# A change to a kernel

A Trainium2 kernel in raw Bass. Each change is traced through the code before it is run; then its result is given, and at the end why.

## The inputs

From the reference program:

~~~python
D_MODEL = 1024
BATCH = 1
SEQ = 256
DEPTH = 1
HEAD_DIM = 64
GRID_W = 64
NA_HEADS = 8
NA_WIN_ROWS = 8
NA_WIN_COLS = 16
NA_QCOL_BLOCK = 16
NA_KCOL_BLOCK = NA_QCOL_BLOCK + NA_WIN_COLS
DIL_CONFIGS = ((128, 1), (512, 4), (2048, 16))
DIL_HEADS_PER_GROUP = 4
DIL_N_GROUPS = len(DIL_CONFIGS)
DIL_QBLOCK = 64
ROT_DIM = HEAD_DIM // 4
ROPE_THETA = 500000.0
NA_WIDTH = NA_HEADS * HEAD_DIM
DIL_WIDTH = DIL_N_GROUPS * DIL_HEADS_PER_GROUP * HEAD_DIM
DIL_OUT_WIDTH = DIL_HEADS_PER_GROUP * HEAD_DIM
IN_WIDTH = 3 * NA_WIDTH + 3 * DIL_WIDTH + 2 * D_MODEL
PEER_HEADS = 8
PEER_NKEYS = 128
PEER_NEXPERTS = PEER_NKEYS * PEER_NKEYS
PEER_QDIM = 256
PEER_TOPK = 16
PEER_CHUNK = 256
PLE_DIM = 256
RMS_EPS = 1e-6
N_META = 16
EPS = 1e-6
SB_HEADS = 8
SB_HEAD_DIM = D_MODEL // 16
SB_WIDTH = SB_HEADS * SB_HEAD_DIM
SB_BLOCK = 128
GLA_HEADS = 4
GLA_DV = D_MODEL // 8
GLA_DK = GLA_DV // 2
GLA_WIDTH = GLA_HEADS * GLA_DV
GLA_KW = GLA_HEADS * GLA_DK
GLA_GATE_RANK = 16
def setup_inputs(seed=0):
    out = dict(first_inputs(seed))
    for name, value in second_inputs(seed + 1).items():
        if name != "x":
            out[name + "_2"] = value
    return out
def setup_inputs(seed=0):
    import zlib
    import numpy as np
    out = dict(_drawn_inputs(seed))
    spreads = {}
    factors = {'qk_norm_dil': 2.736,
     'norm_ple': 3.172,
     'b_gate_up_2': 2.716,
     'sb_norm_g_2': 9.507,
     'gla_norm_g_2': 16.177,
     'norm2_g_2': 9.083,
     'norm_f_g_2': 8.279}
    for name, (base, spread) in spreads.items():
        noise = np.random.default_rng([zlib.crc32(name.encode()), seed]).standard_normal(out[name].shape)
        drawn = base * np.exp(spread * noise) if base else spread * noise
        out[name] = jnp.asarray(drawn.astype(out[name].dtype))
    for name, factor in factors.items():
        out[name] = (out[name] * factor).astype(out[name].dtype)
    return out
~~~

## The kernel

This version passes the check below. Parts that the changes do not touch are left out, as marked.

~~~python
from contextlib import ExitStack
import numpy as np
import concourse.bass as bass
from concourse import mybir
F32 = mybir.dt.float32
U32 = mybir.dt.uint32
ALU = mybir.AluOpType
ACT = mybir.ActivationFunctionType
AX = mybir.AxisListType
P = 128
D = 1024
DC = D // P
TILES = 2
SEQ = TILES * P
EPS = 1e-6
NEG = -1e30
META = 16
HEAD = 64
# ... lines 19 to 21 left out
GRID_W, GRID_ROWS = 64, SEQ // 64
NA_WIN_ROWS, NA_WIN_COLS = 8, 16
# ... lines 24 to 29 left out
GLA_HEADS, GLA_DK, GLA_DV = 4, 64, 128
RANK = 16
GLA_TAU = 16.0
LEVELS = 8
INTER, LAST = LEVELS, LEVELS + 1
# ... lines 35 to 45 left out
BANKS = 5
OUT_BANK = BANKS
# ... lines 48 to 70 left out
    for level in range(1, LEVELS):
# ... lines 72 to 101 left out
def build(nc, a, out):
    ctx = ExitStack()
    with ctx:
# ... lines 105 to 107 left out
        def sem(name):
            if name not in sems:
                sems[name] = ctx.enter_context(nc.semaphore(name))
            return sems[name]
        ring = sb("ring", [RING, 2 * D])
        wring = sb("wring", [WSLOTS, UNIT])
        work = sb("work", [7168])
        pick_tmp = sb("pick_tmp", [13 * PAIR_HEADS * TOPK + 1024 + PAIR_HEADS])
        query2T = sb("query2T", [PEER_HEADS, P])
        X = sb("X", [TILES, D])
# ... lines 118 to 123 left out
        sbk = sb("sbk", [4, META + SEQ])
        sbv = sb("sbv", [3, 512])
        gv = sb("gv", [512])
# ... lines 127 to 143 left out
        arec = sb("arec", [16])
# ... lines 145 to 152 left out
        def cut(base, at, *shape):
            n = int(np.prod(shape))
            v = base[:, at:at + n]
            if len(shape) == 2:
                v = v.rearrange("p (a b) -> p a b", a=shape[0])
            if len(shape) == 3:
                v = v.rearrange("p (a b c) -> p a b c", a=shape[0], b=shape[1])
            return v
# ... lines 161 to 177 left out
        at = len(tk) * PAIR_HEADS * TOPK
# ... lines 179 to 181 left out
        keys_gone = cut(pick_tmp, at, 2 * PAIR_HEADS, KEYS)
        onehot = cut(pick_tmp, at, 2, PAIR_HEADS * TOPK * TOPK)
        ple_gate = cut(work, 0, D)
        sb_log = cut(work, 0, 3, 512)
        sb_tmp = cut(work, 1536, 2, 512)
        sb_a = cut(work, 2560, 3, 512)
        sbq = cut(work, 4096, 4, P)
        gqT = cut(work, 4608, 2, P)
        gkT = cut(work, 4864, 2, META + P)
        lg = cut(work, 5152, 256)
        lrT = cut(work, 5408, META + P)
        silu = cut(work, 5552, 512)
        lg_m = cut(work, 6064, 256)
        klast = cut(work, 6320, 2, P)
        klm = cut(work, 6576, 2, META)
        gvm = cut(work, 6608, 512)
        expd = cut(work, 0, (LEVELS + 2) * P)
# ... lines 199 to 204 stand in the diff
        job = {}
        turns = {"short": 0, "out": 0}
        def place(name):
            assert name not in job, name
            if name[0] in ("stick_o", "gla_o"):
                b, turn = OUT_BANK, turns["out"]
# ... lines 211 to 215 left out
            return bank[b]
        def filled(eng, name):
            b, turn = job[name]
            eng.wait_ge(sem(f"bank_filled{b}"), turn + 1)
            return bank[b]
        def drained(eng, name):
            b, turn = job[name]
            eng.wait_ge(sem(f"bank_drained{b}"), turn + 1)
# ... lines 224 to 227 left out
        NORMS = ["mix0", "mix1", "meta", "ffn0", "ffn1", "ple0", "n10", "n20", "ple1", "n11", "n21", "f0", "f1"]
        norm_no = {n: i for i, n in enumerate(NORMS)}
        GAIN_COL = {"mix": 0, "meta": 2, "ple": 1, "n1": 2}
        GAIN_ROW = {"ffn": 0, "n2": 1, "f": 2}
        def norm_place(name):
            if name == "meta":
                return None, meta_x[0:META, :], meta_h[0:META, :], slice(0, META), META
            t = int(name[-1])
            return t, X[:, t, :], hn[:, t, :], slice(META + t * P, META + (t + 1) * P), P
        X_STATE = {"ffn0": 1, "ffn1": 2, "ple0": 3, "n10": 4, "n20": 5, "ple1": 6, "n11": 7, "n21": 8,
                   "f0": 9, "f1": 10}
# ... lines 239 to 250 stand in the diff
                PLAN[phase].setdefault(turn, []).extend(names)
        plan(0, {g - 1: [("query1", g)] for g in range(1, PICKS)})
        for g in range(1, PICKS):
            plan(0, {2 * g - 1: [("pick_keys", 0, g)], 2 * g: [("pick", 0, g)]})
        for g in range(PICKS):
            plan(0, {2 * g + 7: [("pick_keys", 1, g)], 2 * g + 8: [("pick", 1, g)]})
        plan(1, block2_steps(0))
        plan(2, block2_steps(1))
# ... lines 259 to 265 stand in the diff
                yield [], 0, turns_at[0]
            for k, turn in enumerate(turns_at):
                yield PLAN[phase][turn], turn, turns_at[k + 1] if k + 1 < len(turns_at) else ITERS
        block = ctx.enter_context(nc.Block())
        @block.tensor
        def _(pe):
# ... lines 272 to 279 left out
            def open_bank(name):
                b = place(name)
                n, turn = job[name]
                if turn:
                    pe.wait_ge(sem(f"bank_drained{n}"), turn)
                return b
            def fill(ins, name):
                ins.then_inc(sem(f"bank_filled{job[name][0]}"), 1)
# ... lines 288 to 296 left out
            def norm(name):
                _, _, rows, _, n = norm_place(name)
                pe.wait_ge(sem("rows_normed"), norm_no[name] + 1)
                turn_rows(name, rows, n)
# ... lines 301 to 325 left out
            for t in range(TILES):
                drained(pe, (f"mix{t}", 1))
# ... lines 328 to 340 left out
            for t in range(TILES):
                drained(pe, (("qkT", t), 4))
            for t in range(TILES):
# ... lines 344 to 358 left out
                def weigh(u):
# ... lines 360 to 362 left out
                    drained(pe, (("probT", t, u), 0 if u < 4 else 1))
                    if n in (0, 8):
                        drained(pe, ("in", 7, 1))
# ... lines 366 to 389 left out
            for t in range(TILES):
                drained(pe, (("attnT", t), 1))
# ... lines 392 to 413 left out
            for t in range(TILES):
                drained(pe, (("mergedT", t), 1))
# ... lines 416 to 428 left out
            for t in range(TILES):
                drained(pe, (f"ffn{t}", 1))
            def query1(g):
                for h in (2 * g, 2 * g + 1):
                    fill(to_cols(open_bank(("query1", h)), unit(), both), ("query1", h))
                drained(pe, ("query1", 2 * g + 1))
                key_scores(0, g)
            def key_scores(phase, g):
                t = PHASE_TILE[phase]
                for half in range(2):
                    b = open_bank(("key", phase, g, half))
# ... lines 440 to 447 left out
                    fill(ins, ("key", phase, g, half))
            def pick_keys(phase, g):
                if phase >= 2 and g == 0:
                    drained(pe, ("query2", phase - 2, 1))
                if phase:
# ... lines 453 to 461 stand in the diff
                for u in range(2):
                    ins = to_rows(b, 256 * u, unit(), tile_cols[t], first=True)
                fill(ins, name)
            def ple_up(t):
                w = unit().rearrange("p (c n) -> p c n", c=2)
                for half in range(2):
                    b = open_bank(("ple", t, half))
# ... lines 469 to 471 left out
                        if c == 0 and half == 0:
                            begun(ins)
# ... lines 474 to 482 stand in the diff
            def sbq_(t):
                b = open_bank(("sbq", t))
                for i in range(2):
                    ins = to_cols(b, unit(), tile_cols[t], at=2 * P * i)
                fill(ins, ("sbq", t))
            def low_rank(t):
                kc = block2_cols(t)
                b = open_bank(("lr", t))
                for c in range(DC):
                    ins = nc.tensor.matmul(b[0:RANK, 0:kc.stop - kc.start], w_lr[:, c, :], hT[:, c, kc], start=(c == 0), stop=(c == DC - 1))
                fill(ins, ("lr", t))
            def gla_keys(t):
                fill(to_cols(open_bank(("gk", t)), unit(), block2_cols(t)), ("gk", t))
                fill(to_cols(open_bank(("gq", t)), unit(), tile_cols[t]), ("gq", t))
            def gate_up(t):
                drained(pe, ("lr", t))
                b = open_bank(("z", t))
# ... lines 500 to 521 left out
            def gr(t):
# ... lines 523 to 526 left out
            def stick_scores(t, hg):
                if hg == 0:
                    drained(pe, ("sbq", t))
                    drained(pe, ("sbk", t, 1))
                    drained(pe, ("sbv", t))
                    if t == 0:
                        drained(pe, ("sbv", "meta"))
# ... lines 534 to 540 left out
            def stick_sums(t, hg):
                kbs = key_blocks(t)
                for k, (cols, _, n) in reversed(list(enumerate(kbs))):
# ... lines 544 to 549 left out
                    for i in range(4):
                        e = HEAD * hg
                        nc.tensor.matmul(b[0:n, i * P:(i + 1) * P], sbk[e:e + HEAD, i, cols],
                                         sbq[e:e + HEAD, i, :], start=False, stop=False)
                    ins = nc.tensor.matmul(b[0:n, :], cst("later", n)[:, 0:n], sb_log[0:n, k, :], start=False, stop=True)
                    fill(ins, ("stick_w", t, hg, k))
                out_bank = open_bank(("stick_o", t)) if hg == 0 else bank[OUT_BANK]
                for k in range(len(kbs)):
                    drained(pe, ("stick_w", t, hg, k))
                for i in range(4):
                    h = 2 * i + hg
                    for k, (_, vi, n) in enumerate(kbs):
                        ins = nc.tensor.matmul(out_bank[:, h * HEAD:(h + 1) * HEAD], sb_a[0:n, k, i * P:(i + 1) * P],
                                               sbv[0:n, vi, h * HEAD:(h + 1) * HEAD],
                                               start=(k == 0), stop=(k == len(kbs) - 1))
                if hg == 0:
                    ins.then_inc(sem("stick_half"), 1)
# ... lines 567 to 573 stand in the diff
                    b = open_bank("decay_meta")
                    for dt in range(2):
                        ins = nc.tensor.matmul(b[:, dt * META:(dt + 1) * META], lg_m[0:META, dt * P:(dt + 1) * P],
                                               cst("decay_meta", META), start=True, stop=True)
                    fill(ins, "decay_meta")
                    pe.wait_ge(sem("key_meta"), 1)
                    b = open_bank("klast_meta")
                    for dt in range(2):
                        ins = nc.tensor.transpose(b[0:META, dt * P:(dt + 1) * P], klm[:, dt, :], ident)
                    fill(ins, "klast_meta")
                    drained(pe, "klast_meta")
                    b = open_bank("state_meta")
                    for h in range(GLA_HEADS):
# ... lines 587 to 602 stand in the diff
                    fill(nc.tensor.transpose(b[:, 0:P], gla_k[:, LEVELS, :], ident), ("klast", t, dt))
                for h in (2 * dt, 2 * dt + 1):
                    e = HEAD * (h % 2)
                    for half in range(2):
                        b = open_bank(("gla_a", t, h, half))
                        for i in range(4):
                            level = 4 * half + i
# ... lines 610 to 626 stand in the diff
                    b = open_bank("state0")
                    for h in range(GLA_HEADS):
# ... lines 629 to 635 stand in the diff
            def out2(t, half):
                name = ("out2", half, t)
                b = open_bank(name)
# ... lines 639 to 657 stand in the diff
                        STEPS[name](*where)
            for phase in range(PHASES):
                tile = PHASE_TILE[phase]
# ... lines 661 to 663 left out
                for half in range(2):
                    nc.tensor.matmul(acc[:, half, :], ident, X[:, tile, half * 512:(half + 1) * 512], start=True, stop=False)
# ... lines 666 to 679 left out
        def _(pool):
# ... lines 681 to 705 left out
        def _(sp):
            sp.dma_start(X[:, 0, :], a["x"][0:P, :]).then_inc(sem("x_in"), 16)
            sp.dma_start(X[:, 1, :], a["x"][P:SEQ, :]).then_inc(sem("x_in"), 16)
# ... lines 709 to 729 left out
        def _(act):
            own = [0]
            def step(ins):
                ins.then_inc(sem("act_step"), 1)
                own[0] += 1
                act.wait_ge(sem("act_step"), own[0])
            def drain(ins, name):
                s, _ = drain_sem(name)
# ... lines 738 to 741 left out
            act.dma_start(meta_x[0:META, :], a["meta"]).then_inc(sem("meta_in"), 16)
# ... lines 743 to 750 left out
            def inv_rms(v, width, last=None):
                step(nc.scalar.activation(v, v, ACT.Ln, scale=1.0 / width, bias=EPS))
# ... lines 753 to 755 left out
                else:
                    step(ins)
            def norm(name):
                _, x, rows, cols, n = norm_place(name)
                k = norm_no[name]
                if name in X_STATE:
                    act.wait_ge(sem("x_ready"), X_STATE[name])
                elif name == "meta":
                    act.wait_ge(sem("meta_in"), 16)
                else:
                    act.wait_ge(sem("x_in"), 32)
# ... lines 767 to 774 stand in the diff
                    n = min(4, chunks - 4 * half)
                    drain(nc.scalar.copy(hT[:, 4 * half:4 * half + n, cols],
                                         b[:, 0:n * P].rearrange("p (c t) -> p c t", c=n)), (name, half))
            tile_cols = [slice(META + t * P, META + (t + 1) * P) for t in range(TILES)]
            for name in ("mix0", "mix1", "meta"):
                norm(name)
            for blk in range(12):
                for t in range(TILES):
                    if blk < 5:
# ... lines 784 to 786 left out
                        step(nc.scalar.activation(sq, b[:, :], ACT.Square))
# ... lines 788 to 799 left out
            for t in range(TILES):
                for u in range(8):
# ... lines 802 to 804 left out
                    if u < 4:
                        for i in range(2):
# ... lines 807 to 809 left out
                            if i == 0:
                                step(ins)
# ... lines 812 to 820 left out
                        drain(nc.scalar.copy(probT[:, n % 2, 512 * half:512 * half + w], b[:, 0:w]), (("probT", t, u), half))
            for t in range(TILES):
# ... lines 823 to 830 stand in the diff
            next_gain(1, "ffn1")
            def query1(g):
                for h in (2 * g, 2 * g + 1):
                    b = filled(act, ("query1", h))
                    drain(nc.scalar.copy(qpT[:, 2 * h:2 * h + 2, :], b[:, :].rearrange("p (c t) -> p c t", c=2)), ("query1", h))
            def pick(phase, g):
                act.wait_ge(sem("top_shifted"), PICKS * phase + g + 1)
# ... lines 838 to 845 stand in the diff
            def log_sigmoid(name, rows, dst, signal):
                b = filled(act, name)
# ... lines 848 to 855 stand in the diff
                at, n = new_cols(t)
                for i in range(2):
                    b = filled(act, ("sbk", t, i))
                    drain(nc.scalar.copy(sbk[:, 2 * i:2 * i + 2, at:at + n],
                                         b[:, 0:2 * n].rearrange("p (c t) -> p c t", c=2)), ("sbk", t, i))
            def sbq_(t):
                b = filled(act, ("sbq", t))
                drain(nc.scalar.mul(sbq, b[:, :].rearrange("p (c t) -> p c t", c=4), HEAD ** -0.5), ("sbq", t))
            def low_rank(t):
                _, n = new_cols(t)
# ... lines 866 to 868 left out
            def gla_keys(t):
                _, n = new_cols(t)
                b = filled(act, ("gk", t))
                drain(nc.scalar.copy(gkT[:, :, META + P - n:META + P], b[:, 0:2 * n].rearrange("p (c t) -> p c t", c=2)), ("gk", t))
                b = filled(act, ("gq", t))
                drain(nc.scalar.mul(gqT, b[:, 0:2 * P].rearrange("p (c t) -> p c t", c=2), GLA_DK ** -0.5), ("gq", t))
            def gate_up(t):
# ... lines 876 to 878 left out
            def token_rows(name, t, dst, dst_meta):
                b = filled(act, (name, t))
                drain(nc.scalar.copy(dst, b[:, :]), (name, t))
                if t == 0:
                    b = filled(act, (name, "meta"))
                    drain(nc.scalar.copy(dst_meta, b[0:META, :]), (name, "meta"))
# ... lines 885 to 888 left out
            def gr(t):
                b = filled(act, ("gr", t))
                nc.scalar.activation(silu, b[:, :], ACT.Sigmoid).then_inc(sem("gr_sigmoid"), 1)
            def stick_scores(t, hg):
                nkb = t + 2
                for k in reversed(range(nkb)):
# ... lines 895 to 899 left out
                    step(nc.scalar.activation(tmp, b[0:n, :], ACT.Abs))
                    step(nc.scalar.activation(tmp, tmp, ACT.Exp, scale=-1.0))
                    nc.scalar.activation(tmp, tmp, ACT.Ln, bias=1.0).then_inc(sem("stick_soft"), 1)
            def stick_sums(t, hg):
# ... lines 904 to 909 left out
            def gla_start(t):
                if t == 0:
                    b = filled(act, "decay_meta")
# ... lines 913 to 925 stand in the diff
                        filled(act, "state_meta")
                    drain(nc.scalar.copy(klast[:, dt, :], b[:, 0:P]), ("klast", t, dt))
            def head_norms(t):
# ... lines 929 to 949 stand in the diff
                        STEPS[name](*where)
            for phase in range(PHASES):
# ... lines 952 to 957 left out
            norm("f1")
        @block.vector
        def _(dve):
            own = [0]
            def step(ins):
                ins.then_inc(sem("dve_step"), 1)
                own[0] += 1
                dve.wait_ge(sem("dve_step"), own[0])
# ... lines 966 to 969 left out
            def norm(name):
                _, x, rows, cols, n = norm_place(name)
                k = norm_no[name]
                dve.wait_ge(sem("inv_rms"), k + 1)
                kind = name if name == "meta" else name[:-1]
                if kind in GAIN_ROW:
                    if kind == "ffn":
                        dve.wait_ge(sem("small_in"), SMALL_IN)
                    else:
                        dve.wait_ge(sem("next_gain_in"), 16 * GAIN_ROW[kind])
                    ins = nc.vector.scalar_tensor_tensor(out=rows, in0=x, scalar=stat[0:n, k:k + 1],
                                                         in1=gain[:, 0, :], op0=ALU.mult, op1=ALU.mult)
# ... lines 982 to 987 stand in the diff
                for half in range(2):
                    b = filled(dve, (name, half))
                    drain(nc.vector.tensor_tensor(hT[:, 4 * half:4 * half + 4, cols],
                                                  b[:, 0:4 * n].rearrange("p (c t) -> p c t", c=4),
                                                  g[:, 4 * half:4 * half + 4].unsqueeze(2).to_broadcast([P, 4, n]), ALU.mult), (name, half))
# ... lines 993 to 998 stand in the diff
            for blk in range(8):
                for t in range(TILES):
                    if blk < 5:
                        b_, turn = job[("in", blk, t)]
                        dve.wait_ge(sem(f"bank_drained{b_}"), turn + 1)
                        nc.vector.tensor_reduce(hstat[:, t, 8 * blk:8 * blk + 8], sq.rearrange("p (h d) -> p h d", d=HEAD),
                                                AX.X, ALU.add).then_inc(sem("squares_summed"), 1)
# ... lines 1006 to 1009 left out
            for t in range(TILES):
                dve.wait_ge(sem("qk_inv_rms"), t + 1)
                r = raw[:, t, :].rearrange("p (h d) -> p h d", d=HEAD)
                step(nc.vector.tensor_tensor(r, r, hstat[:, t, :].unsqueeze(2).to_broadcast([P, QK_HEADS, HEAD]), ALU.mult))
# ... lines 1014 to 1026 left out
                nc.vector.tensor_tensor(x2, p[2], p[3], ALU.add).then_inc(sem("qk_ready"), 1)
            for t in range(TILES):
                for u in range(8):
# ... lines 1030 to 1034 left out
                    if u < 4:
# ... lines 1036 to 1041 left out
                        nc.vector.tensor_reduce(m, pv, AX.X, ALU.max, negate=True).then_inc(sem("score_max"), 1)
                    else:
# ... lines 1044 to 1049 left out
                        nc.vector.tensor_reduce(m[:, 0:1], p, AX.X, ALU.max, negate=True).then_inc(sem("score_max"), 1)
# ... lines 1051 to 1059 left out
            for half in range(2):
                c = slice(512 * half, 512 * half + 512)
                for t in range(TILES):
                    b = filled(dve, ("na", half, t))
                    drain(nc.vector.tensor_tensor(hn[:, t, c], sig[:, t, c], b[:, :], ALU.mult), ("na", half, t))
            for half in range(2):
                c = slice(512 * half, 512 * half + 512)
                for t in range(TILES):
                    b = filled(dve, ("dil", half, t))
                    g = sig[:, t, D + 512 * half:D + 512 * half + 512]
                    drain(nc.vector.tensor_tensor(g, g, b[:, :], ALU.mult), ("dil", half, t))
# ... lines 1071 to 1073 left out
            for half in range(2):
                for t in range(TILES):
                    c = slice(512 * half, 512 * half + 512)
                    b = filled(dve, ("out1", half, t))
                    drain(nc.vector.tensor_tensor(X[:, t, c], X[:, t, c], b[:, :], ALU.add), ("out1", half, t))
                    if half:
                        nc.vector.tensor_copy(amax[:, 12:13], X[:, t, 0:1]).then_inc(sem("x_ready"), 1)
            norm("ffn0")
            norm("ffn1")
            def mark(ins):
                ins.then_inc(sem("dve_step"), 1)
                own[0] += 1
                return own[0]
# ... lines 1087 to 1109 left out
            def pick_keys(phase, g):
# ... lines 1111 to 1116 left out
            def pick(phase, g):
# ... lines 1118 to 1137 left out
                n = [mark(nc.vector.tensor_tensor(o3[k], flat_of(u32[place_]).unsqueeze(2).to_broadcast(wide),
                                                  cst("iota").unsqueeze(1).to_broadcast(wide), ALU.is_equal))
                     for k, (place_, _, _) in enumerate(chosen)]
                for k, (_, keys, _) in enumerate(chosen):
                    after(n[k])
                    n[k] = mark(nc.vector.tensor_tensor(o[k], o[k], tk[keys].unsqueeze(2).to_broadcast([P, PAIR_HEADS, TOPK, TOPK]), ALU.mult))
                for k, (_, _, dst) in enumerate(chosen):
                    after(n[k])
                    n[k] = mark(nc.vector.tensor_reduce(flat_of(tk[dst]), o3[k], AX.X, ALU.add))
# ... lines 1147 to 1149 left out
                n = mark(nc.vector.scalar_tensor_tensor(out=pairs_of(eidx[:, t, here]), in0=tk["ia"], scalar=float(KEYS), in1=tk["ib"],
                                                        op0=ALU.mult, op1=ALU.add))
                dve.wait_ge(sem("top_exp"), PICKS * phase + g + 1)
                step(nc.vector.tensor_reduce(top_sum, tk["exp"], AX.X, ALU.add))
                step(nc.vector.reciprocal(top_sum, top_sum))
                nc.vector.tensor_tensor(pairs_of(gates[:, t, here]), tk["exp"],
                                        top_sum.unsqueeze(2).to_broadcast([P, PAIR_HEADS, TOPK]), ALU.mult).then_inc(sem("experts_picked"), 1)
# ... lines 1157 to 1164 stand in the diff
                    drained(dve, ("ple_gate", t, half))
# ... lines 1166 to 1173 stand in the diff
                drain(nc.vector.scalar_tensor_tensor(out=dst, in0=z[0:rows, 0:256], scalar=0.0, in1=dst, op0=ALU.min, op1=ALU.subtract), name)
                nc.vector.tensor_scalar(dst, dst, 1.0 / GLA_TAU, None, ALU.mult).then_inc(sem(signal), 1)
            def low_rank(t):
                dve.wait_ge(sem("x_ready"), X_STATE[f"n1{t}"])
                nc.vector.memset(lrT[0:32, :], 1.0).then_inc(sem("ones_set"), 1)
            def gate_up(t):
                dve.wait_ge(sem("log_gate"), t + 1)
                log_sigmoid(("z", t), P, lg, "log_decay")
# ... lines 1182 to 1184 left out
            def gr(t):
                dve.wait_ge(sem("gr_sigmoid"), t + 1)
                b, _ = job[("gr", t)]
                drain(nc.vector.tensor_tensor(silu, silu, bank[b][:, :], ALU.mult), ("gr", t))
            def stick_scores(t, hg):
                nkb = t + 2
                for k in reversed(range(nkb)):
# ... lines 1192 to 1198 left out
                    drain(nc.vector.scalar_tensor_tensor(out=lv, in0=b[0:n, :], scalar=0.0, in1=tmp, op0=ALU.max, op1=ALU.add), ("stick_z", t, hg, k))
# ... lines 1200 to 1206 left out
            def stick_sums(t, hg):
# ... lines 1208 to 1212 left out
            def gla_start(t):
                if t == 0:
                    drained(dve, "decay_meta")
                    nc.vector.tensor_tensor(klm, klm, gkT[:, :, 0:META], ALU.mult).then_inc(sem("key_meta"), 1)
                    b = filled(dve, "state_meta")
                    for h in range(GLA_HEADS):
                        e = HEAD * (h % 2)
                        ins = nc.vector.tensor_copy(state[e:e + HEAD, h // 2, :], b[e:e + HEAD, h * P:(h + 1) * P])
                        if h < GLA_HEADS - 1:
# ... lines 1222 to 1248 stand in the diff
                    b = filled(dve, "state0")
                    for h in range(GLA_HEADS):
                        e = HEAD * (h % 2)
                        ins = nc.vector.scalar_tensor_tensor(out=state[e:e + HEAD, h // 2, :], in0=state[e:e + HEAD, h // 2, :],
                                                             scalar=arec[e:e + HEAD, h // 2:h // 2 + 1], in1=b[e:e + HEAD, h * P:(h + 1) * P],
                                                             op0=ALU.mult, op1=ALU.add)
                        if h < GLA_HEADS - 1:
# ... lines 1256 to 1262 stand in the diff
                    ins = nc.vector.tensor_reduce(hstat[:, k, 0:heads], sq2.rearrange("p (h d) -> p h d", h=heads), AX.X, ALU.add)
                    if k == 0:
                        step(ins)
                    else:
                        ins.then_inc(sem("mix_squares"), 1)
                dve.wait_ge(sem("mix_inv_rms"), t + 1)
                for k, (heads, w) in enumerate(((SB_HEADS, HEAD), (GLA_HEADS, GLA_DV))):
                    o = hn[:, t, 512 * k:512 * k + 512]
                    ov = o.rearrange("p (h d) -> p h d", h=heads)
                    step(nc.vector.tensor_tensor(ov, ov, hstat[:, k, 0:heads].unsqueeze(2).to_broadcast([P, heads, w]), ALU.mult))
                    step(nc.vector.tensor_tensor(o, o, head_gain[:, k, :], ALU.mult))
                o = hn[:, t, 512:D]
                nc.vector.tensor_tensor(o, o, silu, ALU.mult).then_inc(sem("mixed"), 1)
            def out2(t, half):
                c = slice(512 * half, 512 * half + 512)
                name = ("out2", half, t)
                b = filled(dve, name)
# ... lines 1280 to 1292 stand in the diff
                        STEPS[name](*where)
            for phase in range(PHASES):
                t = PHASE_TILE[phase]
                for steps, lo, hi in segments(phase):
                    background(steps)
                    with dve.Fori(lo, hi) as i:
                        it = i + phase * ITERS
                        for s in range(RING):
                            dve.wait_ge(sem(f"row_in{s}"), (it + 1) * 16)
                            u = ring[:, s, 0:D]
                            nc.vector.tensor_tensor_reduce(out=u, in0=u, in1=hn[:, t, :], scale=1.0, scalar=0.0, op0=ALU.mult, op1=ALU.add,
                                                           accum_out=dot[:, s:s + 1]).then_inc(sem("dots"), 1)
                            dve.wait_ge(sem("gelu"), it * RING + s + 1)
                            nc.vector.tensor_scalar(diag[:, s, :], ident, act_dot[:, s:s + 1], gates[:, t, bass.ds(i * RING + s, 1)],
                                                    ALU.mult, ALU.mult).then_inc(sem("diag_ready"), 1)
                dve.wait_ge(sem("peer_sum"), phase + 1)
                nc.vector.tensor_copy(X[:, t, :].rearrange("p (h d) -> p h d", h=2), acc[:, :, :]).then_inc(sem("x_ready"), 1)
# ... lines 1310 to 1316 left out
def layout(i):
# ... lines 1318 to 1332 left out
    cols = np.clip(np.arange(GRID_W)[None, None] - qc[:, None, None] + NA_WIN_COLS - 1, 0, 2 * NA_WIN_COLS - 2)
# ... lines 1334 to 1366 left out
~~~

## The check

Each version is built for the chip and then run in the instruction-level simulator with its race detector on. The run must end, and the outputs must be finite and agree with the reference within bounds. A version can fail by a data race, a semaphore race, a deadlock, NaN or inf, wrong values, a read of memory that it has not written, or a refusal by the build. The simulator fills memory that was never written with NaN and refuses most reads of bytes that still belong to an earlier tile. The race detector takes semaphore waits and drains, with what follows from them, as order. Queue order serves between TensorE's matmuls and transposes, except in the row-tile case below; on another engine it does not order a compute instruction's write after an earlier compute instruction's read, whatever the distance. It also counts as data races, when nothing orders them, two engines on one PSUM bank and 32-partition quadrant, reads included; two matmuls from different row tiles of one tiling mode into one bank and quadrant; and two Pool instructions in which different Q7 cores both read or both write the same 16 partitions, the cores being counted from each operand's start partition. A wait on an engine's compute instruction covers its earlier compute instructions. Most reads of SBUF or PSUM bytes last written under another tensor's name are refused, padding included.

## Change 1, to the kernel above

~~~diff
--- before.py
+++ after.py
@@ -199,6 +199,7 @@
         gla_q = cut(work, 1280, LEVELS + 1, P)
         gla_k = cut(work, 2432, LEVELS + 1, P)
         gla_a = cut(work, 3584, LEVELS, P)
+        gla_w = cut(work, 6064, 2, P)
         sq2 = cut(work, 0, 512)
         acc = ctx.enter_context(nc.psum_tensor("acc", [P, 2, 512], F32))
         bank = [ctx.enter_context(nc.psum_tensor(f"bank{b}", [P, 512], F32)) for b in range(BANKS + 1)]
@@ -239,12 +240,23 @@
         PHASE_TILE = [0, 1, 0, 1]
         PHASE_OPEN = [1, 3, 6, 9]
         def block2_steps(t):
-            return {0: [("ple_norm", t), ("ple_gate", t, 0)], 1: [("ple_gate", t, 1), ("ple_up", t)],
-                    2: [("norm1", t), ("sbk", t)], 3: [("sbq", t), ("low_rank", t)], 4: [("gla_keys", t), ("gate_up", t)],
-                    5: [("sbv", t)], 6: [("gv", t), ("stick_scores", t, 0)], 7: [("stick_sums", t, 0), ("stick_scores", t, 1)],
-                    8: [("gr", t), ("stick_sums", t, 1)], 9: [("gla_start", t), ("gla", t, 0)], 10: [("gla", t, 1), ("gla_end", t)],
-                    11: [("mixed", t), ("out2", t, 0)], 12: [("out2", t, 1), ("norm2", t)], 13: [("query2", t, 0)],
-                    14: [("query2", t, 1)], 15: [("pick_keys", 2 + t, 0), ("pick", 2 + t, 0)]}
+            ple, n1, n2 = f"ple{t}", f"n1{t}", f"n2{t}"
+            return {0: [("norm_rows", ple), ("norm_cols", ple), ("ple_gate", t, 0)],
+                    1: [("ple_gate", t, 1), ("ple_up", t), ("norm_rows", n1)],
+                    2: [("norm_cols", n1), ("sbk", t)],
+                    3: [("sbq", t), ("low_rank", t)],
+                    4: [("gla_keys", t), ("gate_up", t)],
+                    5: [("sbv", t)],
+                    6: [("stick_scores", t, 0), ("gv", t)],
+                    7: [("stick_sums", t, 0), ("stick_scores", t, 1)],
+                    8: [("stick_sums", t, 1), ("gr", t), ("gla_start", t), ("gla_decay", t, 0)],
+                    9: [("gla_heads", t, 0), ("gla_decay", t, 1)],
+                    10: [("gla_heads", t, 1), ("gla_end", t), ("mixed_rows", t)],
+                    11: [("mixed_cols", t), ("out2", t, 0)],
+                    12: [("out2", t, 1), ("norm_rows", n2)],
+                    13: [("norm_cols", n2), ("query2", t, 0)],
+                    14: [("query2", t, 1)],
+                    15: [("pick_keys", 2 + t, 0), ("pick", 2 + t, 0)]}
         PLAN = [{} for _ in range(PHASES)]
         def plan(phase, steps):
             for turn, names in steps.items():
@@ -259,7 +271,7 @@
         for phase in (2, 3):
             for g in range(1, PICKS):
                 plan(phase, {3 * g - 2: [("pick_keys", phase, g)], 3 * g - 1: [("pick", phase, g)]})
-        plan(3, {3: [("final", 0)]})
+        plan(3, {6: [("final", 0)]})
         def segments(phase):
             turns_at = sorted(PLAN[phase])
             if turns_at[0]:
@@ -453,9 +465,9 @@
                     key_scores(phase, g)
             pe.wait_ge(sem("small_in"), SMALL_IN)
             query1(0)
-            def ple_norm(t):
-                norm(f"ple{t}")
-                drained(pe, (f"ple{t}", 1))
+            def norm_cols(name):
+                norm(name)
+                drained(pe, (name, 1))
             def ple_gate_(t, half):
                 name = ("ple_gate", t, half)
                 b = open_bank(name)
@@ -474,9 +486,6 @@
                     fill(ins, ("ple", t, half))
             def block2_cols(t):
                 return slice(0, META + P) if t == 0 else tile_cols[t]
-            def norm1(t):
-                norm(f"n1{t}")
-                drained(pe, (f"n1{t}", 1))
             def sbk_(t):
                 for i in range(2):
                     fill(to_cols(open_bank(("sbk", t, i)), unit(), block2_cols(t)), ("sbk", t, i))
@@ -567,7 +576,6 @@
                 else:
                     fill(ins, ("stick_o", t))
             def gla_start(t):
-                drained(pe, ("gv", t))
                 if t == 0:
                     drained(pe, ("gv", "meta"))
                     pe.wait_ge(sem("log_decay_meta"), 1)
@@ -587,16 +595,22 @@
                         ins = nc.tensor.matmul(b[:, h * P:(h + 1) * P], klast[0:META, h // 2, :], gvm[0:META, h * P:(h + 1) * P],
                                                start=True, stop=True)
                     fill(ins, "state_meta")
-                pe.wait_ge(sem("log_decay"), t + 1)
-                open_bank(("gla_o", t))
-            def gla(t, dt):
-                out_bank = bank[OUT_BANK]
+            def gla_decay(t, dt):
+                if dt == 0:
+                    pe.wait_ge(sem("log_decay"), t + 1)
+                    drained(pe, ("gk", t))
                 for i in range(3):
                     b = open_bank(("decay", t, dt, i))
                     n = min(512, (LEVELS + 2) * P - 512 * i)
                     ins = nc.tensor.matmul(b[:, 0:n], lg[:, dt * P:(dt + 1) * P], decay[:, 512 * i:512 * i + n],
                                            start=True, stop=True)
                     fill(ins, ("decay", t, dt, i))
+            def gla_heads(t, dt):
+                out_bank = bank[OUT_BANK]
+                if dt == 0:
+                    open_bank(("gla_o", t))
+                    drained(pe, ("gv", t))
+                    drained(pe, "state0" if t else "state_meta")
                 pe.wait_ge(sem("gla_qk"), 2 * t + dt + 1)
                 if t == 0:
                     b = open_bank(("klast", t, dt))
@@ -610,17 +624,16 @@
                             ins = nc.tensor.matmul(b[:, i * P:(i + 1) * P], gla_k[e:e + HEAD, level, :],
                                                    gla_q[e:e + HEAD, level, :], start=True, stop=True)
                         fill(ins, ("gla_a", t, h, half))
-                    drained(pe, ("gla_a", t, h, 1))
-                    if h == 0:
-                        drained(pe, "state0" if t else "state_meta")
+                for h in (2 * dt, 2 * dt + 1):
+                    e = HEAD * (h % 2)
                     o = out_bank[:, h * P:(h + 1) * P]
-                    for level in range(LEVELS):
-                        nc.tensor.matmul(o, gla_a[:, level, :], gv[:, h * P:(h + 1) * P], start=(level == 0), stop=False)
+                    pe.wait_ge(sem("gla_weights"), GLA_HEADS * t + h + 1)
+                    nc.tensor.matmul(o, gla_w[:, h % 2, :], gv[:, h * P:(h + 1) * P], start=True, stop=False)
                     ins = nc.tensor.matmul(o, gla_q[e:e + HEAD, INTER, :], state[e:e + HEAD, dt, :], start=False, stop=True)
-                    if h == GLA_HEADS - 1:
-                        fill(ins, ("gla_o", t))
-                    else:
-                        ins.then_inc(sem("gla_head"), 1)
+                if dt:
+                    fill(ins, ("gla_o", t))
+                else:
+                    ins.then_inc(sem("gla_half"), 1)
             def gla_end(t):
                 if t == 0:
                     drained(pe, ("klast", t, 1))
@@ -629,7 +642,7 @@
                         ins = nc.tensor.matmul(b[:, h * P:(h + 1) * P], klast[:, h // 2, :], gv[:, h * P:(h + 1) * P],
                                                start=True, stop=True)
                     fill(ins, "state0")
-            def mixed(t):
+            def mixed_cols(t):
                 pe.wait_ge(sem("mixed"), t + 1)
                 turn_rows(("mixedT", t), hn[:, t, :], P)
                 drained(pe, (("mixedT", t), 1))
@@ -639,19 +652,16 @@
                 for u in range(2):
                     ins = to_rows(b, 256 * u, unit(), tile_cols[t], first=True)
                 fill(ins, name)
-            def norm2(t):
-                norm(f"n2{t}")
-                drained(pe, (f"n2{t}", 1))
             def query2(t, i):
                 b = open_bank(("query2", t, i))
                 for k in range(2):
                     ins = to_cols(b, unit(), tile_cols[t], at=2 * P * k)
                 fill(ins, ("query2", t, i))
-            STEPS = {"query1": query1, "pick_keys": pick_keys, "ple_norm": ple_norm, "ple_gate": ple_gate_, "ple_up": ple_up,
-                     "norm1": norm1, "sbk": sbk_, "sbq": sbq_, "low_rank": low_rank, "gla_keys": gla_keys, "gate_up": gate_up,
+            STEPS = {"query1": query1, "pick_keys": pick_keys, "norm_cols": norm_cols, "ple_gate": ple_gate_, "ple_up": ple_up,
+                     "sbk": sbk_, "sbq": sbq_, "low_rank": low_rank, "gla_keys": gla_keys, "gate_up": gate_up,
                      "sbv": sbv_, "gv": gv_, "gr": gr, "stick_scores": stick_scores, "stick_sums": stick_sums,
-                     "gla_start": gla_start, "gla": gla, "gla_end": gla_end, "mixed": mixed, "out2": out2, "norm2": norm2,
-                     "query2": query2}
+                     "gla_start": gla_start, "gla_decay": gla_decay, "gla_heads": gla_heads, "gla_end": gla_end,
+                     "mixed_cols": mixed_cols, "out2": out2, "query2": query2}
             def background(steps):
                 for name, *where in steps:
                     if name in STEPS:
@@ -767,8 +777,9 @@
                 v = stat[0:n, k:k + 1]
                 step(nc.scalar.activation(rows, x, ACT.Square, accum_out=v))
                 inv_rms(v, D, "inv_rms")
-                if name[:-1] == "ffn" or name[:-1] == "n2":
-                    turned(name, cols)
+            def norm_cols(name):
+                if name[:-1] in ("ffn", "n2"):
+                    turned(name, norm_place(name)[3])
             def turned(name, cols, chunks=DC):
                 for half in range(-(-chunks // 4)):
                     b = filled(act, (name, half))
@@ -823,8 +834,9 @@
                 turned(("attnT", t), tile_cols[t], 6)
             for t in range(TILES):
                 turned(("mergedT", t), tile_cols[t])
-            norm("ffn0")
-            norm("ffn1")
+            for name in ("ffn0", "ffn1"):
+                norm(name)
+                norm_cols(name)
             def next_gain(row, last):
                 act.wait_ge(sem("rows_normed"), norm_no[last] + 1)
                 act.dma_start(gain[:, :, :], a["gain"][row:row + 1].partition_broadcast(P)).then_inc(sem("next_gain_in"), 16)
@@ -838,8 +850,6 @@
                 nc.scalar.activation(tk["exp"], tk["exp"], ACT.Exp).then_inc(sem("top_exp"), 1)
             query1(0)
             pick(0, 0)
-            def ple_norm(t):
-                norm(f"ple{t}")
             def ple_gate_(t, half):
                 b = filled(act, ("ple_gate", t, half))
                 drain(nc.scalar.activation(ple_gate[:, half * 512:(half + 1) * 512], b[:, :], ACT.Sigmoid), ("ple_gate", t, half))
@@ -848,8 +858,6 @@
                 step(nc.scalar.activation(dst, b[0:rows, 0:256], ACT.Abs))
                 step(nc.scalar.activation(dst, dst, ACT.Exp, scale=-1.0))
                 nc.scalar.activation(dst, dst, ACT.Ln, bias=1.0).then_inc(sem(signal), 1)
-            def norm1(t):
-                norm(f"n1{t}")
             def new_cols(t):
                 return (0, META + P) if t == 0 else (META + P, P)
             def sbk_(t):
@@ -913,13 +921,14 @@
                     drain(nc.scalar.activation(klm, b[:, 0:2 * META].rearrange("p (c t) -> p c t", c=2), ACT.Exp), "decay_meta")
                     b = filled(act, "klast_meta")
                     drain(nc.scalar.copy(klast[0:META, :, :], b[0:META, 0:2 * P].rearrange("p (c t) -> p c t", c=2)), "klast_meta")
-            def gla(t, dt):
+            def gla_decay(t, dt):
                 if dt:
                     act.wait_ge(sem("gla_qk"), 2 * t + 1)
                 for i in range(3):
                     n = min(512, (LEVELS + 2) * P - 512 * i)
                     b = filled(act, ("decay", t, dt, i))
                     drain(nc.scalar.activation(expd[:, 512 * i:512 * i + n], b[:, 0:n], ACT.Exp), ("decay", t, dt, i))
+            def gla_heads(t, dt):
                 if t == 0:
                     b = filled(act, ("klast", t, dt))
                     if dt == 0:
@@ -929,21 +938,18 @@
                 act.wait_ge(sem("mix_squares"), t + 1)
                 inv_rms(hstat[:, 0, 0:SB_HEADS], HEAD, "")
                 inv_rms(hstat[:, 1, 0:GLA_HEADS], GLA_DV, "mix_inv_rms")
-            def mixed(t):
-                head_norms(t)
+            def mixed_cols(t):
                 turned(("mixedT", t), tile_cols[t])
-            def norm2(t):
-                norm(f"n2{t}")
             def query2(t, i):
                 b = filled(act, ("query2", t, i))
                 drain(nc.scalar.copy(query2T[:, 4 * i:4 * i + 4, :], b[:, :].rearrange("p (c t) -> p c t", c=4)), ("query2", t, i))
             def final(t):
                 next_gain(2, "n21")
                 norm(f"f{t}")
-            STEPS = {"query1": query1, "pick": pick, "ple_norm": ple_norm, "ple_gate": ple_gate_, "norm1": norm1, "sbk": sbk_,
+            STEPS = {"query1": query1, "pick": pick, "norm_rows": norm, "norm_cols": norm_cols, "ple_gate": ple_gate_, "sbk": sbk_,
                      "sbq": sbq_, "low_rank": low_rank, "gla_keys": gla_keys, "gate_up": gate_up, "sbv": sbv_, "gv": gv_, "gr": gr,
-                     "stick_scores": stick_scores, "stick_sums": stick_sums, "gla_start": gla_start, "gla": gla, "mixed": mixed,
-                     "norm2": norm2, "query2": query2, "final": final}
+                     "stick_scores": stick_scores, "stick_sums": stick_sums, "gla_start": gla_start, "gla_decay": gla_decay,
+                     "gla_heads": gla_heads, "mixed_rows": head_norms, "mixed_cols": mixed_cols, "query2": query2, "final": final}
             def background(steps):
                 for name, *where in steps:
                     if name in STEPS:
@@ -982,6 +988,11 @@
                     ins.then_inc(sem("rows_normed"), 1)
                     return
                 nc.vector.tensor_scalar(rows, x, stat[0:n, k:k + 1], None, ALU.mult).then_inc(sem("rows_normed"), 1)
+            def norm_cols(name):
+                _, _, _, cols, n = norm_place(name)
+                kind = name if name == "meta" else name[:-1]
+                if kind in GAIN_ROW:
+                    return
                 g = gain_col[:, GAIN_COL[kind], :]
                 if kind == "mix":
                     dve.wait_ge(sem("gains_in"), 32)
@@ -993,6 +1004,7 @@
             dve.wait_ge(sem("const_in"), 16)
             for name in ("mix0", "mix1", "meta"):
                 norm(name)
+                norm_cols(name)
             dve.wait_ge(sem("masks_in"), 32)
             bias = na_bias.rearrange("p h (j k) -> p (h j) k", k=GRID_W)
             step(nc.vector.tensor_tensor(bias, bias, cst("na_cols").unsqueeze(1).to_broadcast([P, NA_HEADS * 6, GRID_W]), ALU.add))
@@ -1157,8 +1169,6 @@
                 dve.wait_ge(sem("experts_picked"), PICKS * phase + g + 1)
             pick_keys(0, 0)
             pick(0, 0)
-            def ple_norm(t):
-                norm(f"ple{t}")
             def ple_up(t):
                 for half in range(2):
                     c = slice(512 * half, 512 * half + 512)
@@ -1166,8 +1176,6 @@
                     b = filled(dve, ("ple", t, half))
                     drain(nc.vector.tensor_tensor(ple_gate[:, c], ple_gate[:, c], b[:, :], ALU.mult), ("ple", t, half))
                 nc.vector.tensor_tensor(X[:, t, :], X[:, t, :], ple_gate, ALU.add).then_inc(sem("x_ready"), 1)
-            def norm1(t):
-                norm(f"n1{t}")
             def log_sigmoid(name, rows, dst, signal):
                 b, _ = job[name]
                 z = bank[b]
@@ -1222,27 +1230,30 @@
                             step(ins)
                         else:
                             drain(ins, "state_meta")
-            def gla(t, dt):
+            def gla_decay(t, dt):
                 for i in range(3):
                     drained(dve, ("decay", t, dt, i))
                 ev = expd.rearrange("p (l t) -> p l t", t=P)
                 if dt:
-                    dve.wait_ge(sem("gla_head"), 3 * t + 2)
-                step(nc.vector.tensor_tensor(gla_q, ev[:, 0:LEVELS + 1, :], gqT[:, dt, :].unsqueeze(1).to_broadcast([P, LEVELS + 1, P]), ALU.mult))
+                    dve.wait_ge(sem("gla_half"), t + 1)
+                mark(nc.vector.tensor_tensor(gla_q, ev[:, 0:LEVELS + 1, :], gqT[:, dt, :].unsqueeze(1).to_broadcast([P, LEVELS + 1, P]), ALU.mult))
                 if t == 0:
-                    step(nc.vector.tensor_copy(arec[:, dt:dt + 1], ev[:, INTER, P - 1:P]))
+                    mark(nc.vector.tensor_copy(arec[:, dt:dt + 1], ev[:, INTER, P - 1:P]))
                 kk = gkT[:, dt, META:META + P]
-                step(nc.vector.tensor_tensor(gla_k[:, LEVELS, :], ev[:, LAST, :], kk, ALU.mult))
+                mark(nc.vector.tensor_tensor(gla_k[:, LEVELS, :], ev[:, LAST, :], kk, ALU.mult))
                 nc.vector.tensor_tensor(gla_k[:, 0:LEVELS, :], ev[:, 0:LEVELS, :], kk.unsqueeze(1).to_broadcast([P, LEVELS, P]), ALU.mult) \
                     .then_inc(sem("gla_qk"), 1)
+            def gla_heads(t, dt):
                 for h in (2 * dt, 2 * dt + 1):
                     if h:
-                        dve.wait_ge(sem("gla_head"), 3 * t + h)
+                        dve.wait_ge(sem("gla_weights"), GLA_HEADS * t + h)
                     for half in range(2):
                         b = filled(dve, ("gla_a", t, h, half))
                         ls = slice(4 * half, 4 * half + 4)
                         drain(nc.vector.tensor_tensor(gla_a[:, ls, :], b[:, :].rearrange("p (l t) -> p l t", l=4), pairs[:, ls, :], ALU.mult),
                               ("gla_a", t, h, half))
+                    nc.vector.tensor_reduce(gla_w[:, h % 2, :], gla_a.rearrange("p l t -> p t l"), AX.X, ALU.add) \
+                        .then_inc(sem("gla_weights"), 1)
             def gla_end(t):
                 attention_sums("gla_o", t, 1)
                 if t == 0:
@@ -1256,7 +1267,7 @@
                             step(ins)
                         else:
                             drain(ins, "state0")
-            def mixed(t):
+            def mixed_rows(t):
                 for k, heads in enumerate((SB_HEADS, GLA_HEADS)):
                     o = hn[:, t, 512 * k:512 * k + 512]
                     step(nc.vector.tensor_tensor(sq2, o, o, ALU.mult))
@@ -1280,13 +1291,12 @@
                 drain(nc.vector.tensor_tensor(X[:, t, c], X[:, t, c], b[:, :], ALU.add), name)
                 if half:
                     nc.vector.tensor_copy(amax[:, 12:13], X[:, t, 0:1]).then_inc(sem("x_ready"), 1)
-            def norm2(t):
-                norm(f"n2{t}")
             def final(t):
                 norm(f"f{t}")
-            STEPS = {"pick_keys": pick_keys, "pick": pick, "ple_norm": ple_norm, "ple_up": ple_up, "norm1": norm1, "low_rank": low_rank,
-                     "gate_up": gate_up, "gr": gr, "stick_scores": stick_scores, "stick_sums": stick_sums, "gla_start": gla_start,
-                     "gla": gla, "gla_end": gla_end, "mixed": mixed, "out2": out2, "norm2": norm2, "final": final}
+            STEPS = {"pick_keys": pick_keys, "pick": pick, "norm_rows": norm, "norm_cols": norm_cols, "ple_up": ple_up,
+                     "low_rank": low_rank, "gate_up": gate_up, "gr": gr, "stick_scores": stick_scores, "stick_sums": stick_sums,
+                     "gla_start": gla_start, "gla_decay": gla_decay, "gla_heads": gla_heads, "gla_end": gla_end,
+                     "mixed_rows": mixed_rows, "out2": out2, "final": final}
             def background(steps):
                 for name, *where in steps:
                     if name in STEPS:
~~~

### Trace

1. The diff in order.
- `gla_w = cut(work, 6064, 2, P)`: new view of `work` columns 6064 to 6320.
- `block2_steps`: norms split into rows and cols, `gla` split into `gla_decay` and `gla_heads`, `mixed` split; `gv` and `gr` move behind the stick steps.
- `plan(3, {6: [("final", 0)]})`: turn 3 becomes turn 6.
- TensorE: `norm_cols`; `gla_start` loses its `gv` wait, `log_decay` wait and the `gla_o` opening; `gla_decay` and `gla_heads` take them; eight matmuls per head become one on `gla_w`; `gla_head` becomes `gla_half`; `gla_weights` is new.
- ScalarE: the same splits.
- VectorE: the same splits, `step` becomes `mark` in `gla_decay`, and a `tensor_reduce` into `gla_w` is added.

2. Does `gla_w` overlap live data? `lg_m` is `cut(work, 6064, 256)`, the same bytes; `silu` ends at 6064 and `klast` starts at 6320. `lg_m` is read by TensorE in `gla_start(0)` for `decay_meta`. VectorE passes `drained(dve, "decay_meta")` before any `gla_heads`, and that drain follows the fill of the bank. The read is therefore over. The view shares the tensor `work`, so the name is unchanged, and each half is written in full before TensorE reads it.

3. Arithmetic. Formerly `sum over level of gla_a[level].T @ gv`; now VectorE forms `gla_w[k,t] = sum over l gla_a[k,l,t]` through `"p l t -> p t l"` with `AX.X`, and one matmul follows. The product is linear, so the value is the same. Shapes: input [128,128,8], output [128,128], all F32 in SBUF, legal for VectorE along the free dimension.

4. The reduce reads `gla_a` right after `drain(...)` wrote it. VectorE needs a semaphore for this, as the Trainium skill's Vector page warns of same-engine reads after writes. The body of VectorE's `drain` is left out. `log_sigmoid` has `drain(... out=dst ...)` and then `tensor_scalar(dst, dst, ...)` with nothing printed between; `ple_up` reads `ple_gate` straight after a `drain` too. Both are in the version that passes this detector, which is evidence that `drain` waits for its own count. The point closes on that inference.

5. Reuse of `gla_a` and `gla_w`, t=0.
- h=0: no wait, two drains, reduce, `gla_weights`=1.
- h=1: `wait_ge(gla_weights, 1)`, so h=0's reduce has finished reading before `gla_a` is overwritten. It becomes 2.
- h=2: VectorE first runs `gla_decay(0,1)` with `wait_ge(gla_half, 1)`, which TensorE raises after h=1's last matmul. So `gla_w[:,0]` is free; `wait_ge(gla_weights, 2)` frees `gla_a`.
- h=3: wait 3, then 4.
- t=1, h=0: no wait, but `gla_end(0)` needed `gla_o` filled, which follows h=3's matmuls and therefore its weights.
TensorE waits for `4t+h+1`: 1,2,3,4 then 5 to 8. The counts agree.

6. `gla_half`: one increment per t at dt=0, and VectorE waits for t+1. The `gla_q` and `gla_k` reads of dt=0 precede that increment in TensorE order, so dt=1's writes are safe. ScalarE's `expd` rewrite for dt=1 waits for `gla_qk >= 2t+1`, on the last of four VectorE instructions; a wait covers the earlier ones, so the `mark` forms suffice. Those four write disjoint places (`gla_q`, `arec`, two parts of `gla_k`) and read only `expd`, `gqT`, `gkT`. `mark` counts `own`, so later `step` waits remain exact. `arec` is read in `gla_end`, behind `gla_qk`, TensorE and `gla_a` fills.

7. Moving decay ahead of the `gla_o` opening. Previously TensorE waited for `stick_o` to drain before decay. Now ScalarE may write `expd` (0 to 1280, over `sb_log`) while VectorE evacuates `stick_o`. The last TensorE reads of `sb_log` and `sb_a` precede the decay fills in its queue, and stick work was drained (`stick_w`) before that. VectorE's `gla_q` and `gla_k` writes follow the decay drains. VectorE's `stick_sums` body is left out; nothing printed has it read `work` after `stick_w`. The OUT_BANK itself is still guarded, since `open_bank(("gla_o", t))` opens `gla_heads(t,0)` before any matmul into it.

8. Deadlock, t=0, dt=0: TensorE opens `klast`, then four `gla_a` banks, five short banks in rotation. ScalarE drains `klast` after `state_meta`, filled already. VectorE drains h=0 and h=1 needing only fills and its own `gla_weights`. TensorE then waits for the weights. Nothing needs `gla_half` before TensorE can raise it. `state_meta` is drained in `gla_start(0)`, earlier on VectorE. No cycle.

9. Row tiles in `gla_o`. For h=0 the state matmul uses rows 0 to 63; for h=1 rows 64 to 127, the same 64-row mode and the same bank and quadrants. Formerly VectorE's `gla_head` wait and the `gla_a` drain stood between; now only `gla_weights` does, and it does not depend on h=0's state matmul. Is this a race? Between the two stands h=1's `gla_w` matmul with K=128, which uses all rows. It follows h=0's matmul and precedes h=1's in queue order, and the order full-array then rows 64 to 127 is already needed within a head. By transitivity the two are ordered, if the detector grants queue order between a full-height and a 64-row matmul. The Trainium skill's tensor page says matmuls start and complete in program order, while its PSUM page warns of different row tiles of one mode colliding. This closes with a remaining doubt about how the detector sees it. Between h=1 and h=2 `gla_half` orders as well.

10. Accumulation: each head is `start=True` on `gla_w`, then `start=False` on the state, adjacent. A later head's clear of the bank's bits hits finished sums only. Sound.

11. Norm split. VectorE `norm` ends after `rows_normed`; `norm_cols` does the drains and returns for `ffn`, `n2`, `f`. The first norms call both. `norm_rows(n1)` at turn 1 waits for `x_ready >= 4` (t=0), raised by `ple_up`, itself behind TensorE's earlier transposes, so ScalarE's scratch write to `hn` is safe. `n2` likewise waits for 5 from `out2(t,1)`. ScalarE turns `n2` in `norm_cols`; the `ffn` loop calls it. Order of NORMS is kept.

12. Weight units: `sbv`, `gv`, `gr`, `out2` keep their relative order, and the stick steps printed take no unit, so the stream still matches. The removed `gv` wait reappears in `gla_heads` before the first use of `gv`. `mixed_rows` writes `sq2` after `expd` was read, ordered through `gla_qk` and the fills. `final` at turn 6 runs after `x_ready` 9.

13. No certain fault was met. The riskiest access is h=1's state matmul in the bank that h=0's row tile wrote; the intervening `nc.tensor.matmul(o, gla_w[:, h % 2, :], ...)` over all rows closes it. The `gla_a` read after `drain` is second. The forecast is a pass, with a data race as the main alternative.

Verdict before the run: it passes the check (chance of passing: 72 in 100).

### Result

The version failed with a data race.

~~~text
PsumBankConflict: PSUM bank conflict (core 0): PE WRITE(bank5) and the earlier PE WRITE(bank5) both use PSUM bank 7, partitions 0-31, and nothing orders them: the earlier instruction is PE instruction #1654 and engine PE is only synchronized with PE instructions through #1652. PSUM collision: two Tensor Engine matmuls from different row tiles (stationary operands at SBUF partitions 0 and 64, tiling mode 64x128) write the same PSUM bank quadrant (partitions 0-127 and 0-127) without ordering. The PE array runs different row tiles of one tiling mode concurrently; on trn2 this is NRT error 1004 (PSUM_COLLISION) at 4 or more fp32 columns per matmul and silently wrong sums at 1-2 columns.
Prior Instruction I-2386 :  PE Matmult out=[dt.float32@bank5_set:[[512, 128], [1, 128]]] in=[dt.float32@state_set:[[256, 64], [1, 128]], dt.float32@work_set+2304:[[7168, 64], [1, 128]]] start_tensor_calc=False stop_tensor_calc=True tile_size=(64, 128) tile_position=(0, 0) 
Current Instruction I-2389 :  PE Matmult out=[dt.float32@bank5_set+128:[[512, 128], [1, 128]]] in=[dt.float32@state_set+16384:[[256, 64], [1, 128]], dt.float32@work_set+461056:[[7168, 64], [1, 128]]] start_tensor_calc=False stop_tensor_calc=True tile_size=(64, 128) tile_position=(64, 0)  update:S[gla_half]++1
~~~

## Trying a fix

Step 9 met this pair and closed it wrongly. I-2386 is head 0's `state` matmul at row 0, I-2389 head 1's at row 64. Queue order across the `gla_w` matmul is no order between row tiles. Heads 2 and 3 repeat it; the old `gla_head` round trip must be replaced.

~~~diff
--- before.py
+++ after.py
@@ -629,6 +629,10 @@
                     o = out_bank[:, h * P:(h + 1) * P]
                     pe.wait_ge(sem("gla_weights"), GLA_HEADS * t + h + 1)
+                    if h % 2:
+                        pe.wait_ge(sem("gla_head"), 2 * t + dt + 1)
                     nc.tensor.matmul(o, gla_w[:, h % 2, :], gv[:, h * P:(h + 1) * P], start=True, stop=False)
                     ins = nc.tensor.matmul(o, gla_q[e:e + HEAD, INTER, :], state[e:e + HEAD, dt, :], start=False, stop=True)
+                    if h % 2 == 0:
+                        ins.then_inc(sem("gla_head"), 1)
                 if dt:
                     fill(ins, ("gla_o", t))
~~~

Each even head's state matmul raises `gla_head`, and TensorE waits for it before the odd head writes the bank. The counts run 1, 2 for t=0 and 3, 4 for t=1, one increment per wait. Heads 1 and 2 stay ordered through `gla_half` and `gla_qk`. TensorE waits only on its own earlier matmul, so no cycle arises. The remaining risk is a fault in the second half or the second tile that this stop hid. Chance of passing: 87 in 100.

The patched version passed the check.

The pass confirms that `gla_head` closes the pair for heads 0 and 1 and for 2 and 3, and that no hidden fault remained for this check; the version was not run on a chip. It cures the fault. The wait stands before the odd head's `gla_w` matmul, one matmul earlier than the colliding write needs.

## Why change 1 failed

The check's text decides the case: queue order serves between TensorE's matmuls and transposes, "except in the row-tile case below". Before the change, VectorE's `gla_head` wait and TensorE's wait on the next head's `gla_a` drains carried each head's completion back. On a chip the outcome stays unclear: the Trainium skill's PSUM page reports collisions between different row tiles of one tiling mode, and change 1 was not run on a chip.

The trace in hindsight. Step 9 found the exact pair and closed it wrongly: "By transitivity the two are ordered, if the detector grants queue order". No semaphore in the printed lines that `gla_heads` waits for depends on the even head's state matmul before the odd head's.

The removed lines showed the protection: `ins.then_inc(sem("gla_head"), 1)`, VectorE's `dve.wait_ge(sem("gla_head"), 3 * t + h)`, and TensorE's `drained(pe, ("gla_a", t, h, 1))`. Step 9 listed the loss and then excused it. Step 13 repeats the closing and is false with it.

Step 9's remark on h=1 to h=2 holds, through `gla_half` and `gla_qk`. It missed h=2 to h=3, which has the same gap.

To carry over. When a change removes a wait between two matmuls from different row tiles of one tiling mode that write one PSUM bank and quadrant, look for a path through semaphore waits or drains from the first matmul's completion to the second. A full-height matmul queued between them does not count as that path in this check.
